# A change to a kernel

A Trainium2 kernel in Tile. Each change is traced through the code before it is run; then its result is given, and at the end why.

## The inputs

From the reference program:

~~~python
D_MODEL = 1024
BATCH = 1
SEQ = 256
DEPTH = 2
MLA_HEADS = 8
MLA_NOPE_DIM = 64
MLA_ROPE_DIM = 32
MLA_V_DIM = 64
MLA_Q_LORA = 256
MLA_KV_LORA = 128
ROPE_THETA = 10000.0
FOX_HEADS = 8
FOX_HEAD_DIM = 64
Q_BLOCK = 128
D_FF = 3584
N_EXPERTS = 8
TOP_K = 2
RMS_EPS = 1e-6
MLA_WIDTH = MLA_HEADS * MLA_V_DIM
FOX_WIDTH = FOX_HEADS * FOX_HEAD_DIM
MLA_QK_DIM = MLA_NOPE_DIM + MLA_ROPE_DIM
IN_WIDTHS = (MLA_Q_LORA, MLA_KV_LORA, MLA_ROPE_DIM, FOX_WIDTH, FOX_WIDTH, FOX_WIDTH, FOX_HEADS, D_MODEL, D_MODEL)
IN_COLS = sum(IN_WIDTHS)
N_DENSE = (DEPTH + 1) // 2
N_MOE = DEPTH // 2
kernel_name = "hybrid_mla_fox_gated_moe_adaln"
_drawn_inputs = setup_inputs
def setup_inputs(seed: int = 0) -> dict:
    key = jax.random.key(seed)
    ks = iter(jax.random.split(key, 40))
    def nrm(shape, scale):
        return jax.random.normal(next(ks), shape, jnp.float32) * scale
    def gain(shape):
        return 1.0 + nrm(shape, 0.02)
    x = nrm((BATCH, SEQ, D_MODEL), 1.0)
    c = nrm((BATCH, D_MODEL), 1.0)
    offsets = jax.random.randint(next(ks), (BATCH, 1), 0, 2048, dtype=jnp.int32)
    positions = offsets + jnp.arange(SEQ, dtype=jnp.int32)[None, :]
    return {
        "x": x,
        "c": c,
        "positions": positions,
        "ada_w": nrm((DEPTH, 2, D_MODEL, 3 * D_MODEL), 0.5 * D_MODEL ** -0.5),
        "ada_b": nrm((DEPTH, 2, 3 * D_MODEL), 0.02),
        "norm_mix_g": gain((DEPTH, D_MODEL)),
        "norm_ffn_g": gain((DEPTH, D_MODEL)),
        "w_in": nrm((DEPTH, D_MODEL, IN_COLS), D_MODEL ** -0.5),
        "b_forget": jax.random.uniform(next(ks), (DEPTH, FOX_HEADS), jnp.float32, 1.0, 4.0),
        "q_norm_g": gain((DEPTH, MLA_Q_LORA)),
        "w_uq": nrm((DEPTH, MLA_Q_LORA, MLA_HEADS * MLA_QK_DIM), MLA_Q_LORA ** -0.5),
        "kv_norm_g": gain((DEPTH, MLA_KV_LORA)),
        "w_ukv": nrm((DEPTH, MLA_KV_LORA, MLA_HEADS * (MLA_NOPE_DIM + MLA_V_DIM)), MLA_KV_LORA ** -0.5),
        "w_branch_mla": nrm((DEPTH, MLA_WIDTH, D_MODEL), MLA_WIDTH ** -0.5),
        "w_branch_fox": nrm((DEPTH, FOX_WIDTH, D_MODEL), FOX_WIDTH ** -0.5),
        "w_out": nrm((DEPTH, D_MODEL, D_MODEL), D_MODEL ** -0.5),
        "dense_w_gate": nrm((N_DENSE, D_MODEL, D_FF), D_MODEL ** -0.5),
        "dense_w_up": nrm((N_DENSE, D_MODEL, D_FF), D_MODEL ** -0.5),
        "dense_w_down": nrm((N_DENSE, D_FF, D_MODEL), D_FF ** -0.5),
        "moe_w_router": nrm((N_MOE, D_MODEL, N_EXPERTS), D_MODEL ** -0.5),
        "moe_w_gate": nrm((N_MOE, N_EXPERTS, D_MODEL, D_FF), D_MODEL ** -0.5),
        "moe_w_up": nrm((N_MOE, N_EXPERTS, D_MODEL, D_FF), D_MODEL ** -0.5),
        "moe_w_down": nrm((N_MOE, N_EXPERTS, D_FF, D_MODEL), D_FF ** -0.5),
        "final_norm_g": gain((D_MODEL,)),
    }
def setup_inputs(seed=0):
    import zlib
    import numpy as np
    out = dict(_drawn_inputs(seed))
    spreads = {}
    factors = {'norm_mix_g': 8.0,
     'norm_ffn_g': 3.563,
     'q_norm_g': 8.0,
     'kv_norm_g': 8.0,
     'final_norm_g': 2.908}
    for name, (base, spread) in spreads.items():
        noise = np.random.default_rng([zlib.crc32(name.encode()), seed]).standard_normal(out[name].shape)
        drawn = base * np.exp(spread * noise) if base else spread * noise
        out[name] = __import__('jax').numpy.asarray(drawn.astype(out[name].dtype))
    for name, factor in factors.items():
        out[name] = (out[name] * factor).astype(out[name].dtype)
    return out
~~~

## The kernel

This version passes the check below. Parts that the changes do not touch are left out, as marked.

~~~python
from contextlib import ExitStack, contextmanager
import concourse.bass as bass
import concourse.tile as tile
from concourse import mybir
from concourse._compat import with_exitstack
F32 = mybir.dt.float32
F32R = mybir.dt.float32r
BF16 = mybir.dt.bfloat16
I32 = mybir.dt.int32
AF = mybir.ActivationFunctionType
OP = mybir.AluOpType
AX = mybir.AxisListType
P = 128
D = 1024
KT = D // P
S = 256
NT = S // P
DEPTH = 2
H = 8
HD = 64
FF = 3584
NE = 8
EPS = 1e-6
NEG = -1e30
TWO_PI = 6.283185307179586
INV_FREQ = [1.0, 0.5623413324356079, 0.3162277638912201, 0.17782793939113617,
# ... lines 27 to 32 left out
MAGIC = 12582912.0
RAW_BUFS = 4
RAWX_BUFS = 7
GK = 3
FA = 1
PLACES = [["a", "b", "c", 0, 2, 4], [8, 10]]
GK0 = 3
WB = 8
WC = 0
MD = (2, 5)
LT = 3
HL_BUFS = 3
DBG = None
def dbg(name, ap):
    if DBG is not None:
        DBG(name, ap)
class Unit:
    def __init__(self, parts, zero=None):
        self.parts = parts
        self.zero = zero
class Work:
    def __init__(self, fn):
        self.fn = fn
# ... lines 56 to 64 left out
):
    nc = tc.nc
    PSUM = bass.MemoryType.PSUM
    cst = ctx.enter_context(tc.tile_pool(name="cst", bufs=1))
    wp = ctx.enter_context(tc.tile_pool(name="wp", bufs=1))
    sm = ctx.enter_context(tc.tile_pool(name="sm", bufs=2))
    ps = ctx.enter_context(tc.tile_pool(name="ps", bufs=1, space=PSUM))
    dr = ctx.enter_context(tc.tile_pool(name="dr", bufs=1, space=bass.MemoryType.DRAM))
    def pA():
        return ps.tile([P, 512], F32, tag="A", name="pA", bufs=4)
    def pB():
        return ps.tile([P, 512], F32, tag="B", name="pB", bufs=4)
# ... lines 77 to 80 left out
    ts = nc.vector.tensor_scalar
    ENG = mybir.EngineType
    NOSYNC = mybir.DependencyInfo(mybir.DependencyClass.NoSync, mybir.DependencyReason.DATA)
    @contextmanager
    def in_order(*engines):
        had = {i.name for i in nc.cur_bb.bb.instructions}
        yield
        last = {}
        for i in nc.cur_bb.bb.instructions:
            if i.name in had or i.engine not in engines:
                continue
            if i.engine in last:
                tc.add_manual_dep(i, last[i.engine].name, NOSYNC, reason="in_order")
            last[i.engine] = i
    def bcast_rows(ap, n):
        return bass.AP(tensor=ap.tensor, offset=ap.offset, ap=[[0, P]] + [list(d) for d in ap.ap][-n:])
    class Stream:
        def __init__(self):
            self.chunks = []
            self.items = []
            self.nd = 0
            self.ni = 0
            self.out = []
            self.popped = 0
            self.deferred = []
            self.slots = [(wp, "raw", RAW_BUFS)] * RAW_BUFS
            self.turn = 0
            self.held = []
            self.gates = []
        def chunk(self, loads, items):
            ch = {"loads": loads, "tile": None}
            self.chunks.append(ch)
            for k, it in enumerate(items):
                self.items.append((ch, it, k == len(items) - 1))
        def dma(self):
            if self.nd >= len(self.chunks):
                return
            ch = self.chunks[self.nd]
            self.nd += 1
            pool, tag, bufs = self.slots[self.turn % len(self.slots)]
            self.turn += 1
            t = pool.tile([P, 2048], F32, tag=tag, name="raw", bufs=bufs)
            ch["tile"] = t
            for dst, src in ch["loads"]:
                nc.sync.dma_start(dst(t), src)
        def prime(self):
            for _ in range(RAW_BUFS):
                self.dma()
        def widen(self, pool, n):
            k = self.turn % len(self.slots)
            self.slots = [(pool, "rawx", n)] * n + self.slots[k:] + self.slots[:k]
            self.turn = 0
            for _ in range(n):
                self.dma()
        def step(self, after=None):
            with ExitStack() as order:
                for ins in self.gates if after is None else after:
                    order.enter_context(tc.issue_after(ins))
                rest = self.step_()
            if after is not None:
                return rest
            with ExitStack() as order:
                for ins in self.gates:
                    order.enter_context(tc.issue_after(ins))
                rest()
        def step_(self):
# ... lines 147 to 151 left out
            else:
                hi = wp.tile([P, 2048], F32R, tag="hi", name="hi", bufs=HL_BUFS)
                lo = wp.tile([P, 2048], F32R, tag="lo", name="lo", bufs=HL_BUFS)
                if it.zero is not None:
                    nc.gpsimd.memset(it.zero(hi).bitcast(F32), 0.0)
                    nc.gpsimd.memset(it.zero(lo).bitcast(F32), 0.0)
                for dst, src in it.parts:
                    act(dst(hi), src(raw), AF.Copy)
                self.out.append((hi, lo))
            def rest():
                if not isinstance(it, Work):
                    for dst, src in it.parts:
                        tt(dst(lo), src(raw), dst(hi), op=OP.subtract)
                if last:
                    self.dma()
            return rest
        def run_deferred(self, force=False):
            rest = []
            for n, fn in self.deferred:
                if force or n <= 0:
                    fn()
                else:
                    rest.append((n - 1, fn))
            self.deferred = rest
        def defer(self, n, fn):
            self.deferred.append((n, fn))
        def hold(self, a, take, prod):
            self.held.append([a, take, None, prod])
        def late_pe(self):
            for h in self.held:
                h[2] = pA()
                h[3](h[2], h[0])
        def late_dve(self):
            for a, take, p, _ in self.held:
                take(p)
            self.held = []
        def pop(self):
            self.run_deferred()
            self.popped += 1
            while len(self.out) < self.popped + HL_BUFS - 1 and self.ni < len(self.items):
                self.step()
            return self.out[self.popped - 1]
    W = Stream()
    full = lambda n=2048: (lambda t: t[:, :n])
    grid = lambda n, k=KT, a=0, b=None: (
        lambda t: t[:, :k * n].rearrange("p (k f) -> p k f", f=n)[:, :, a:n if b is None else b])
    rows = lambda w: w.rearrange("(k p) f -> p k f", p=P)
    def chunk_ws(w, a, n=256):
        W.chunk([(grid(n, w.shape[0] // P), rows(w[:, a:a + n]))], [Unit([(full(w.shape[0] // P * n),) * 2])])
    def chunk_wm(w, a):
        for h in range(2):
            W.chunk([(grid(512, 4), rows(w[512 * h:512 * h + 512, a:a + 512]))], [Unit([(full(),) * 2])])
    def chunk_rows(w, r):
        for h in range(2):
            W.chunk([(grid(D, 2), rows(w[r + 256 * h:r + 256 * h + 256, :]))], [Unit([(full(),) * 2])])
    def chunk_in_a(l):
        chunk_ws(w_in[l], 0)
        raw_a = lambda a, b: grid(160, KT, a, b)
        raw_f = lambda t: t[:, KT * 160:KT * 168].rearrange("p (k f) -> p k f", f=8)
        dst = lambda a, b: grid(256, KT, a, b)
        parts = [(dst(0, 128), raw_a(0, 128)), (dst(128, 136), raw_f),
                 (dst(160, 176), raw_a(144, 160)), (dst(176, 192), raw_a(128, 144)),
                 (dst(192, 224), raw_a(128, 160)), (dst(224, 256), raw_a(128, 160))]
        W.chunk([(raw_a(0, 160), rows(w_in[l][:, 256:416])), (raw_f, rows(w_in[l][:, 1952:1960]))],
                [Unit(parts, zero=dst(136, 160))])
    def chunk_lora(l):
        raw_q = lambda a, b: (lambda t: t[:, :1536].rearrange("p (k h f) -> p k h f", k=2, h=H)[:, :, :, a:b])
        dst = lambda a, b: (lambda t: t[:].rearrange("p (k h f) -> p k h f", k=2, h=H)[:, :, :, a:b])
        W.chunk([(grid(768, 2), rows(w_uq[l]))],
                [Unit([(dst(0, 96), raw_q(0, 96)), (dst(96, 112), raw_q(80, 96)), (dst(112, 128), raw_q(64, 80))])])
        W.chunk([(full(1024), w_ukv[l])],
                [Unit([(lambda t, b=b: t[:, b * 512:b * 512 + 512].rearrange("p (h f) -> p h f", f=HD),
                        grid(P, H, b * HD, b * HD + HD)) for b in range(2)])])
    def chunk_ada(l, i, j, fn):
        for h in range(2):
            W.chunk([(grid(512, 4), rows(ada_w[l, i][512 * h:512 * h + 512, j * 512:j * 512 + 512]))],
                    [Work(lambda raw, h=h: fn(raw, h))])
    xp = ctx.enter_context(tc.tile_pool(name="xp", bufs=1))
    pre_cm = tc.tile_pool(name="pre", bufs=1, reuse_waits="tile")
    pre = pre_cm.__enter__()
    ini_cm = tc.tile_pool(name="ini", bufs=1)
    ini = ini_cm.__enter__()
    xs = ini.tile([P, NT, D], F32, name="xs")
    prm = ini.tile([P, P], F32, name="prm")
    prm2 = ini.tile([6, P], F32, name="prm2")
    cr = ini.tile([8, P], F32, name="cr")
    nc.sync.dma_start(cr, c.rearrange("o (b p) -> (o b) p", p=P))
    nc.sync.dma_start(xs, x[0].rearrange("(t p) d -> p t d", p=P))
    jp = pre.tile([P, P], I32, name="jp")
    nc.gpsimd.iota(jp, pattern=[[1, P]], base=0, channel_multiplier=-1)
    nc.gpsimd.dma_start(prm[0:96, :], ada_b.rearrange("l i (b p) -> (l i b) p", p=P))
    nc.gpsimd.dma_start(prm[96:112, :], norm_mix_g.rearrange("l (b p) -> (l b) p", p=P))
    nc.gpsimd.dma_start(prm[112:128, :], norm_ffn_g.rearrange("l (b p) -> (l b) p", p=P))
    nc.gpsimd.dma_start(prm2[0:4, :], q_norm_g.rearrange("l (b p) -> (l b) p", p=P))
    nc.gpsimd.dma_start(prm2[4:6, :], kv_norm_g)
    bfc = cst.tile([8, DEPTH], F32, name="bfc")
    nc.gpsimd.dma_start(bfc, b_forget.rearrange("l h -> h l"))
    posi = pre.tile([P, S], I32, name="posi")
    nc.gpsimd.dma_start(posi, bcast_rows(positions[0], 1))
    ident = cst.tile([P, P], F32, name="ident")
    ts(ident, jp, 0.0, None, op0=OP.is_equal)
    ones = cst.tile([P, P], F32, name="ones")
    nc.vector.memset(ones, 1.0)
    epsc = cst.tile([P, 1], F32, name="epsc")
    nc.vector.memset(epsc, EPS)
    mask3 = pre.tile([P, 3 * P], F32, name="mask3")
    nc.vector.memset(mask3[:, P:2 * P], 0.0)
    ts(mask3[:, 0:P], jp, 0.0, NEG, op0=OP.is_gt, op1=OP.mult)
    ts(mask3[:, 2 * P:], jp, 0.0, NEG, op0=OP.is_gt, op1=OP.mult)
    one8 = pre.tile([8, S], F32, name="one8")
    nc.vector.memset(one8, 1.0)
    invr = pre.tile([1, 8, 16], F32, name="invr")
    for j, v in enumerate(INV_FREQ):
        nc.gpsimd.memset(invr[:, :, j:j + 1], v)
    prmc = pre.tile([P, P], F32, name="prmc")
    prmc2 = pre.tile([P, 6], F32, name="prmc2")
    pt = pA()
    nc.tensor.transpose(pt[:, 0:8], cr, ident[:8, :8])
    sc = cst.tile([P, KT], F32, name="sc")
    act(sc, pt[:, 0:8], AF.Silu)
    mod = [[cst.tile([P, 24], F32, name=f"mod{l}{i}") for i in range(2)] for l in range(DEPTH)]
    gsc = [[cst.tile([P, KT], F32, name=f"gsc{l}{i}") for i in range(2)] for l in range(DEPTH)]
    gate_b = {}
    accs = {}
    def ada_acc(raw, h):
        w3 = grid(512, 4)(raw)
        if h == 0:
            accs[0] = sm.tile([P, 512], F32, tag="acc", name="acc")
        a = accs[0]
        for k in range(4):
            s_ = sc[:, 4 * h + k:4 * h + k + 1]
            if h == 0 and k == 0:
                ts(a, w3[:, k, :], s_, None, op0=OP.mult)
            else:
                stt(a, w3[:, k, :], s_, a, op0=OP.mult, op1=OP.add)
        return a
    def ada_sum(p, a, start=True):
        for b in range(4):
            mm(p[:, b:b + 1], a[:, b * P:b * P + P], ones[:, 0:1], start=start and b == 0, stop=b == 3,
               skip_group_check=True)
    def ada_cols(l, i, j, a):
        p = pA()
        ada_sum(p, a)
        ada_take(l, i, j, p)
    def ada_take(l, i, j, p):
        s = slice(4 * j, 4 * j + 4)
        pb = 24 * (2 * l + i)
        tt(mod[l][i][:, s], p[:, 0:4], prmc[:, pb + 4 * j:pb + 4 * j + 4], op=OP.add)
        if j in (2, 3):
            g0 = (96 if i == 0 else 112) + 8 * l + 4 * (j - 2)
            stt(gsc[l][i][:, 4 * (j - 2):4 * (j - 2) + 4], mod[l][i][:, s], 1.0, prmc[:, g0:g0 + 4],
                op0=OP.add, op1=OP.mult)
    def ada_first(l, i, j):
        def fn(raw, h):
            if h == 0:
                ada_acc(raw, h)
                return
            p = pA()
            w3 = grid(512, 4)(raw)
            for k in range(4):
                mm(p, sc[:, 4 + k:5 + k].to_broadcast([P, P]), w3[:, k, :], start=(k == 0), stop=False)
            mm(p, ones, accs[0], start=False, stop=True)
            cols = sm.tile([P, 4], F32, tag="cols", name="cols")
            for b in range(4):
                junk = pre.tile([P, P], F32, tag="junk", name="junk", bufs=2)
                stt(junk, p[:, b * P:b * P + P], 1.0, ident, op0=OP.mult, op1=OP.mult, accum_out=cols[:, b:b + 1])
            ada_take(l, i, j, cols)
        return fn
    def ada_fn(l, i, j):
        def fn(raw, h):
            a = ada_acc(raw, h)
            if h == 1:
                W.defer(2, lambda: ada_cols(l, i, j, a))
        return fn
    def ada_bcast_fn(l, i, j):
        def fn(raw, h):
            a = ada_acc(raw, h)
            def take(p):
                o = (j - 4) * 512
                tt(gate_b["g"][:, o:o + 512], p, gate_b["b"][:, o:o + 512], op=OP.add)
            if h == 1:
                W.hold(a, take, lambda p, a_: mm(p, ones, a_, start=True, stop=True))
        return fn
    for j in (2, 0):
        chunk_ada(0, 0, j, ada_first(0, 0, j))
    for l in range(DEPTH):
        early = [(l, 0, 4), (l, 0, 5)]
        rest = [(l, 1, j) for j in (2, 3, 0, 1)]
        early = (early + rest if l == 0 else rest + early)[6 - len(PLACES[l]):]
        def some(place):
            for e, at in zip(early, PLACES[l]):
                if at == place:
                    chunk_ada(*e, ada_fn(*e))
# ... lines 345 to 368 left out
        if l == 0:
# ... lines 370 to 372 left out
            for i in range(14):
                chunk_ws(dense_w_gate[0], i * 256)
                chunk_ws(dense_w_up[0], i * 256)
                if extra and i >= FA:
                    e = extra.pop(0)
                    chunk_ada(*e, ada_fn(*e) if len(extra) > 1 else ada_bcast_fn(*e))
                if (i >= 2 and i % 2 == 0) or i == 13:
                    chunk_rows(dense_w_down[0], (i - 2) // 2 * 512 if i < 13 else 6 * 512)
    last = None
    for e in range(NE):
        for j in range(7):
            chunk_wm(moe_w_gate[0, e], j * 512)
            chunk_wm(moe_w_up[0, e], j * 512)
            if last is not None:
                chunk_rows(moe_w_down[0, last[0]], last[1] * 512)
            last = (e, j)
    chunk_rows(moe_w_down[0, last[0]], last[1] * 512)
    W.prime()
    trig = pre.tile([P, 3, S], F32, name="trig")
    sgn = pre.tile([P, 1], F32, name="sgn")
    nc.vector.memset(sgn, 1.0)
    nc.vector.memset(sgn[64:80], -1.0)
    nc.vector.memset(sgn[96:112], -1.0)
    pt = pB()
    mm(pt[:, 0:2], invr[:].rearrange("o a b -> o (a b)"), ones[0:1, 0:2], start=True, stop=True)
    invc = pre.tile([P, 1], F32, name="invc")
    nc.vector.tensor_copy(invc, pt[:, 0:1])
    def rope_tables(pool):
        ang = pool.tile([P, S], F32, tag="yh0", name="ang")
        kk = pool.tile([P, S], F32, tag="yl0", name="kk")
        nc.vector.tensor_copy(kk, posi)
        ts(ang, kk, invc, None, op0=OP.mult)
        ts(kk, ang, 1.0 / TWO_PI, None, op0=OP.mult)
        ts(kk, kk, MAGIC, None, op0=OP.add)
        ts(kk, kk, -MAGIC, None, op0=OP.add)
        for cc in (C1, C2, C3):
            stt(ang, kk, -cc, ang, op0=OP.mult, op1=OP.add)
        ts(ang, ang, 3.1415925, -3.1415925, op0=OP.min, op1=OP.max)
        act(kk, ang, AF.Sin, scale=0.5)
        act(trig[:, 2, :], ang, AF.Sin)
        tt(kk, kk, kk, op=OP.mult)
        ts(trig[:, 0, :], kk, -2.0, 1.0, op0=OP.mult, op1=OP.add)
        ts(trig[:, 1, :], trig[:, 2, :], sgn, None, op0=OP.mult)
        nc.vector.tensor_copy(trig[64:96, 2, :], trig[64:96, 0, :])
        nc.vector.tensor_copy(trig[96:128, 2, :], trig[96:128, 1, :])
    xT = xp.tile([P, KT, S], F32, tag="xT", name="xT")
    for g in range(4):
        p = pA()
        for kk_ in range(2):
            for t in range(NT):
                k = 2 * g + kk_
                nc.tensor.transpose(p[:, kk_ * S + t * P:kk_ * S + t * P + P], xs[:, t, k * P:k * P + P], ident)
        nc.scalar.copy(xT[:, 2 * g:2 * g + 2, :], p)
    pt = pA()
    nc.tensor.transpose(pt[:, 0:128], prm, ident)
    nc.tensor.transpose(pt[:, 128:134], prm2, ident[:6, :6])
    nc.scalar.copy(prmc, pt[:, 0:128])
    nc.scalar.copy(prmc2, pt[:, 128:134])
    ini_cm.__exit__(None, None, None)
    hl_cm = tc.tile_pool(name="hl", bufs=1, reuse_waits="tile")
    hl = hl_cm.__enter__()
    class Sums:
        def __init__(self, direct):
            self.direct = direct
            self.t = None
            self.rest = []
        def add(self, k):
            sq = sm.tile([P, S], F32, tag="sq", name="sq", bufs=3)
            self.sq_ins = act(sq, xT[:, k, :], AF.Square).ins
            if k in self.direct:
                if k == self.direct[-1] and self.t is not None and k - 1 in self.direct:
                    self.part(self.t, False, False)
                    self.t = None
                self.part(sq, k == self.direct[0], k == self.direct[-1] and self.t is None)
            elif self.t is None:
                self.t = sq
            else:
                n = pre.tile([P, S], F32, tag="ssum", name="ssum", bufs=2)
                nc.gpsimd.tensor_tensor(n, self.t, sq, op=OP.add)
                self.t = n
        def part(self, sq, first, last):
            if first:
                self.p = pB()
            for t in range(NT):
                mm(self.p[:, 2 * t:2 * t + 2], sq[:, t * P:t * P + P], ones[:, 0:2], start=first and t == 0,
                   stop=last and t == NT - 1, skip_group_check=True)
    def warm(n):
        if n:
            p = pB()
            for _ in range(n):
                mm(p[:, 0:P], ones, ones, start=True, stop=True)
    def norm_of(sums, between=None, cols=True, busy=WB):
        with in_order(ENG.PE):
            if sums.t is not None:
                sums.part(sums.t, not sums.direct, True)
            p = sums.p
            warm(busy)
        if between is not None:
            between()
        v = sm.tile([P, NT, 3], F32, tag="nv", name="nv")
        y = sm.tile([P, NT, 5], F32, tag="ny", name="ny")
        yi = sm.tile([P, NT], I32, tag="nyi", name="nyi")
        w = sm.tile([P, NT], F32, tag="nw", name="nw")
        with in_order(ENG.DVE):
            ts(v[:, :, 0], p[:, 0:4:2], 1.0 / D, EPS, op0=OP.mult, op1=OP.add)
            ts(yi, v[:, :, 0].bitcast(I32), 1, None, op0=OP.logical_shift_right)
            for n in (1, 2):
                ts(v[:, :, n], v[:, :, 0], 0.25 ** n, None, op0=OP.mult)
            ts(y[:, :, 0].bitcast(I32), yi, -1.0, float(0x5f3759df), op0=OP.mult, op1=OP.add)
            for n in range(3):
                for t in range(NT):
                    c = y[:, t, n:n + 1]
                    stt(w[:, t:t + 1], c, c, v[:, t, n:n + 1], op0=OP.mult, op1=OP.mult)
                if n == 2:
                    ts(y[:, :, 4], y[:, :, 2], -0.125, None, op0=OP.mult)
                for t in range(NT):
                    c = y[:, t, 2 * n:2 * n + 1] if n == 2 else y[:, t, n:n + 1]
                    ts(y[:, t, n + 1:n + 2], w[:, t:t + 1], -3.0, c, op0=OP.add, op1=OP.mult)
        y = y[:, :, 3]
        if cols:
            with in_order(ENG.PE):
                for t in range(NT):
                    mm(p[:, S + t * P:S + t * P + P], y[:, t:t + 1].to_broadcast([P, P]), ident, start=True, stop=True)
                warm(WC)
        return y, p[:, S:2 * S]
    def rms_of(pool, pss, spans):
        w = spans[-1][1]
        v = pool.tile([P, 512], F32, tag="t1", name="rmv", bufs=1)
        r = pool.tile([P, 512], F32, tag="t0", name="rms", bufs=1)
        y = sm.tile([P, 512], F32, tag="acc", name="rmy")
        for a, b, n in spans:
            act(v[:, a:b], pss[:, a:b], AF.Identity, bias=epsc, scale=1.0 / n)
        act(r[:, :w], v[:, :w], AF.Ln)
        act(r[:, :w], r[:, :w], AF.Exp, scale=-0.5)
# ... lines 507 to 510 left out
    def modulate(l, i, pss):
        _, r = norm_of(pss, W.late_pe) if isinstance(pss, Sums) else pss
        hh = hl.tile([P, KT, S], F32R, tag="hh", name="hh")
        hL = hl.tile([P, KT, S], F32R, tag="hl", name="hL")
        us = {}
        def first(k):
            us[k] = sm.tile([P, S], F32, tag="u", name="u", bufs=2)
            stt(us[k], xT[:, k, :], gsc[l][i][:, k:k + 1], r, op0=OP.mult, op1=OP.mult)
        with in_order(ENG.DVE, ENG.Activation):
            first(0)
            for k in range(KT):
                a = act(hh[:, k, :], us[k], AF.Identity, bias=mod[l][i][:, k:k + 1])
                if k + 1 < KT:
                    first(k + 1)
                v = stt(hL[:, k, :], us[k], mod[l][i][:, k:k + 1], hh[:, k, :], op0=OP.add, op1=OP.subtract)
                if k == (GK if l + i else GK0):
                    W.gates = [a.ins, v.ins]
        W.late_dve()
        return hh, hL
    def ws3(o, wh, wl, xh, xl, start, stop, **kw):
        mm(o, wh, xh, start=start, stop=False, **kw)
        mm(o, wh, xl, start=False, stop=False, **kw)
        mm(o, wl, xh, start=False, stop=stop, **kw)
    def wm3(o, wh, wl, xh, xl, start, stop):
        mm(o, xh, wh, start=start, stop=False)
        mm(o, xh, wl, start=False, stop=False)
        mm(o, xl, wh, start=False, stop=stop)
    def unit_ws(o, u, xh, xl, kts=KT, n=256, m0=0):
        h3 = u[0][:, :kts * n].rearrange("p (k f) -> p k f", f=n)
        l3 = u[1][:, :kts * n].rearrange("p (k f) -> p k f", f=n)
        for m in range(2):
            f = slice((m0 + m) * P, (m0 + m) * P + P)
            for k in range(kts):
                ws3(o[:, m * S:m * S + S], h3[:, k, f], l3[:, k, f], xh[:, k, :], xl[:, k, :], k == 0, k == kts - 1)
    def two_ws(hh, hL):
        u = [W.pop() for _ in range(2)]
        p = [pA() for _ in range(2)]
        for k in range(KT):
            for i in range(2):
                h3, l3 = [a[:].rearrange("p (k f) -> p k f", f=256) for a in u[i]]
                for m in range(2):
                    f = slice(m * P, m * P + P)
                    ws3(p[i][:, m * S:m * S + S], h3[:, k, f], l3[:, k, f], hh[:, k, :], hL[:, k, :],
                        k == 0 and m == 0, k == KT - 1 and m == 1, skip_group_check=True)
        return p
    def mixer(l, pss, router=None):
        with tc.tile_pool(name=f"me{l}", bufs=1, reuse_waits="tile") as me, \
                tc.tile_pool(name=f"mx{l}", bufs=1, reuse_waits="tile") as mx, \
                tc.tile_pool(name=f"mw{l}", bufs=2, reuse_waits="tile") as mw:
            hh, hL = modulate(l, 0, pss)
            dbg(f"hh{l}", hh)
            dbg(f"hL{l}", hL)
# ... lines 563 to 565 left out
            lq = mx.tile([P, 3, S], F32, tag="yh1", name="lq")
            act(lq[:, 0:2, :], p0, AF.Square)
            act(lq[:, 2, :], p1[:, 0:S], AF.Square)
            kr = mx.tile([P, 3, S], F32, tag="yl1", name="kr")
            act(kr[64:96, 0, :], p1[32:64, S:2 * S], AF.Copy)
# ... lines 571 to 573 left out
            fz = me.tile([P, 4, S], F32, tag="vf", name="fz")
# ... lines 575 to 581 left out
            dcum = dr.tile([8, S], F32, name=f"dcum{l}")
            nc.gpsimd.dma_start(dcum, ncum)
            ncb = me.tile([P, H, S], F32, tag="ncb", name="ncb")
            nc.gpsimd.dma_start(ncb, dcum[:].rearrange("(o h) t -> o h t", o=1).to_broadcast([P, H, S]))
            fqT = me.tile([P, 4, S], F32, tag="fq", name="fqT")
            fkT = me.tile([P, 4, S], F32, tag="fk", name="fkT")
            def f_proj(dst, half, scale):
                p = pA()
                unit_ws(p, W.pop(), hh, hL)
                act(dst[:, 2 * half:2 * half + 2, :], p, AF.Copy, scale=scale)
# ... lines 592 to 598 left out
            lh = mx.tile([P, 3, S], F32R, tag="yh0", name="lh")
            ll = mx.tile([P, 3, S], F32R, tag="yl0", name="ll")
# ... lines 601 to 607 left out
            kT = mx.tile([P, H, S], F32, tag="kT", name="kT")
# ... lines 609 to 612 left out
            ncc = mx.tile([P, NT, 8], F32, tag="ncc", name="ncc")
# ... lines 614 to 616 left out
            qT = mx.tile([P, H, S], F32, tag="qT", name="qT")
# ... lines 618 to 640 left out
            vm = me.tile([P, NT, 512], F32, tag="vm", name="vm")
            vf = me.tile([P, NT, 512], F32, tag="vf", name="vf")
# ... lines 643 to 647 left out
            def d_table(h):
                dm = mw.tile([P, 3 * P], F32, tag="dm", name="dm")
                nc.gpsimd.tensor_scalar(dm[:, 0:P], ncb[:, h, 0:P], ncc[:, 0, h:h + 1], None, op0=OP.subtract)
                nc.gpsimd.tensor_scalar(dm[:, P:], ncb[:, h, :], ncc[:, 1, h:h + 1], None, op0=OP.subtract)
                nc.gpsimd.tensor_tensor(dm, dm, mask3, op=OP.add)
                return dm
            yh = {b: mx.tile([P, 4, S], F32R, tag=f"yh{b}", name="yh") for b in range(2)}
            yl = {b: mx.tile([P, 4, S], F32R, tag=f"yl{b}", name="yl") for b in range(2)}
            sg = {}
            st = {}
            def att_s(i):
# ... lines 659 to 669 left out
                pr_ = mw.tile([P, 3 * P], F32, tag="pr", name="pr", bufs=3)
                mx_ = mw.tile([P, 8], F32, tag="mx", name="mx", bufs=3)
# ... lines 672 to 682 left out
            def att_t(i):
                pr_ = st[i]
                p = pB()
                for a in range(3):
                    nc.tensor.transpose(p[:, a * P:a * P + P], pr_[:, a * P:a * P + P], ident)
                pt_ = mw.tile([P, 3 * P], F32, tag="pt", name="pt", bufs=2)
                nc.scalar.copy(pt_, p[:, 0:3 * P])
                st[i] = pt_
# ... lines 691 to 705 left out
            def filler():
# ... lines 707 to 718 left out
                for g in range(8):
                    p = pA()
                    unit_ws(p, W.pop(), hh, hL)
                    if g % 4 == 0:
                        sg[g // 4] = mx.tile([P, KT, S], F32, tag=("qT", "kT")[g // 4], name="sg")
# ... lines 724 to 753 left out
            mh = hl.tile([P, KT, S], F32R, tag="hh", name="mh")
            ml = hl.tile([P, KT, S], F32R, tag="hl", name="ml")
            for half in range(2):
# ... lines 757 to 763 left out
                for g in range(2):
                    m = 4 * half + 2 * g
                    t0 = mw.tile([P, 2, S], F32, tag="t0", name="t0", bufs=1)
                    t1 = mw.tile([P, 2, S], F32, tag="t1", name="t1", bufs=1)
# ... lines 768 to 784 left out
    def dense(pss):
        with tc.tile_pool(name="ff", bufs=2, reuse_waits="tile") as fp:
            hh, hL = modulate(0, 1, pss)
            yp = [pB() for _ in range(4)]
            def down(prev, u, first, last):
                ah, al = prev
                h3 = u[0][:].rearrange("p (a f) -> p a f", f=D)
                l3 = u[1][:].rearrange("p (a f) -> p a f", f=D)
                for a in range(2):
                    for m in range(KT):
                        o = yp[m // 2][:, (m % 2) * S:(m % 2) * S + S]
                        f = slice(m * P, m * P + P)
                        ws3(o, h3[:, a, f], l3[:, a, f], ah[:, a, :], al[:, a, :],
                            first and a == 0 and m % 2 == 0, last and a == 1 and m % 2 == 1, skip_group_check=True)
            q = []
            nd = 0
            for i in range(14):
# ... lines 802 to 806 left out
                sl = fp.tile([P, 512], F32, tag="sl", name="sl")
# ... lines 808 to 811 left out
                ah = fp.tile([P, 2, S], F32R, tag="ah", name="ah", bufs=4)
                al = fp.tile([P, 2, S], F32R, tag="al", name="al", bufs=4)
# ... lines 814 to 827 left out
    def moe(l, pss):
        with tc.tile_pool(name="ma", bufs=1, reuse_waits="tile") as ma, \
                tc.tile_pool(name="rx", bufs=1, reuse_waits="tile") as rx, \
                tc.tile_pool(name="mo", bufs=1, reuse_waits="tile") as mo, \
                tc.tile_pool(name="mv", bufs=2, reuse_waits="tile") as mv:
            W.widen(rx, RAWX_BUFS)
            h1 = mo.tile([P, NT, D], F32R, tag="h1", name="h1")
            h2 = mo.tile([P, NT, D], F32R, tag="h2", name="h2")
            XG = {}
            OHM = {}
            def onehot(e):
                oh = mv.tile([P, NT, 2 * P], F32R, tag="oh", name="oh")
                for t in range(NT):
                    for a in range(2):
                        ts(oh[:, t, a * P:a * P + P], slot, rank[:, t, e + a:e + a + 1], None, op0=OP.is_equal)
                OHM[e] = oh
            def modulated(p, xh, xl, k, n):
                v = sm.tile([P, S], F32, tag="sq", name="gv", bufs=3)
                g_, s_ = gsc[l][1][:, k:k + 1], mod[l][1][:, k:k + 1]
                if k in MD:
                    ts(v[:, 0:n], p, g_, s_, op0=OP.mult, op1=OP.add)
                else:
                    act(v[:, 0:n], p, AF.Identity, scale=g_, bias=s_)
                i1 = act(xh[:, k, 0:n], v[:, 0:n], AF.Copy)
                i2 = tt(xl[:, k, 0:n], v[:, 0:n], xh[:, k, 0:n], op=OP.subtract)
                return [i1.ins, i2.ins]
            def gather(e, ks=range(KT)):
                oh = OHM[e]
                if e not in XG:
                    XG[e] = [mv.tile([P, KT, 2 * P], F32R, tag=n, name=n, bufs=1) for n in ("xh", "xl")]
# ... lines 858 to 867 left out
            def proj(p, e, ahead=()):
                xh, xl = XG[e - e % 2]
                o = (e % 2) * P
                for half in range(2):
                    u = W.pop()
                    for k in range(4):
                        kk2 = 4 * half + k
                        wm3(p, u[0][:, k * 512:k * 512 + 512], u[1][:, k * 512:k * 512 + 512],
                            xh[:, kk2, o:o + P], xl[:, kk2, o:o + P], kk2 == 0, kk2 == KT - 1)
                        if kk2 < len(ahead):
                            W.gates = ahead[kk2]()
            xp_ = {}
            def split1(t, g):
                act(h1[:, t, g * 512:g * 512 + 512], xp_[t, g], AF.Copy, scale=rc[:, t:t + 1])
            def split2(t, g):
                o = slice(g * 512, g * 512 + 512)
                stt(h2[:, t, o], xp_[t, g], rc[:, t:t + 1], h1[:, t, o], op0=OP.mult, op1=OP.subtract)
            def between():
                rest.append(W.step([pss.sq_ins]))
                for k in (6, 7):
                    router(k)
                lgs = sm.tile([P, S], F32, tag="u", name="lgs", bufs=2)
                nc.scalar.copy(lgs[0:8], pl[0:8, 0:S])
                for t in range(NT):
                    for g in range(2):
                        p = pA()
                        for k in range(4):
                            nc.tensor.transpose(p[:, k * P:k * P + P], xT[:, 4 * g + k, t * P:t * P + P], ident)
                        xp_[t, g] = p
                    nc.tensor.transpose(pt[:, 8 * t:8 * t + 8], lgs[0:8, t * P:t * P + P], ident[:8, :8])
# ... lines 898 to 900 left out
            L = mo.tile([P, NT, NE], F32, tag="L", name="L")
            with in_order(ENG.PE, ENG.Activation, ENG.DVE):
# ... lines 903 to 908 left out
                x2 = xp.tile([P, NT, D], F32, tag="xT", name="x2")
                def keep(t, g):
                    nc.scalar.copy(x2[:, t, g * 512:g * 512 + 512], xp_[t, g])
# ... lines 912 to 925 left out
            OHT = {}
            def onehot_t(e):
                oh = OHM[e - e % 2]
                a = e % 2
                p = pB()
                for t in range(NT):
                    mm(p[:, t * P:t * P + P], oh[:, t, a * P:a * P + P], idr, start=True, stop=True)
                o = mv.tile([P, S], F32R, tag="oht", name="oht")
                act(o, p[:, 0:S], AF.Copy)
                OHT[e] = o
            def gated(y, g):
                f = slice(g * 512, g * 512 + 512)
                yh = ma.tile([P, 512], F32R, tag="yh", name="yh")
                yl = ma.tile([P, 512], F32R, tag="yl", name="yl")
                v = sm.tile([P, 512], F32, tag="acc", name="yg")
                tt(v, y, gate_b["g"][:, f], op=OP.mult)
                act(yh, v, AF.Copy)
                tt(yl, v, yh, op=OP.subtract)
                return yh, yl
            def scatter(e, o, y):
                for g in range(2):
                    yh, yl = gated(y[g], g)
                    for t in range(NT):
                        f = slice(g * 512, g * 512 + 512)
                        p = pB()
                        mm(p, o[:, t * P:t * P + P], yh, start=True, stop=False)
                        mm(p, o[:, t * P:t * P + P], yl, start=False, stop=True)
                        stt(x2[:, t, f], p, comb[:, t, e:e + 1], x2[:, t, f], op0=OP.mult, op1=OP.add)
            Y = {}
            def trans(a, tags=("ath", "atl")):
                p = pB()
                for k in range(4):
                    nc.tensor.transpose(p[:, k * P:k * P + P], a[:, k * P:k * P + P], ident)
                ah, al = [mv.tile([P, KT, 2 * P] if n[0] == "x" else [P, 4, P], F32R, tag=n, name=n, bufs=1)[:, 0:4, 0:P]
                          for n in tags]
                act(ah, p, AF.Copy)
                tt(al, p[:].rearrange("p (a s) -> p a s", a=4), ah, op=OP.subtract)
                return ah, al
            def down(e, j, at):
                ah, al = at
                if j == 0:
                    Y[e] = [pB() for _ in range(2)]
                for half in range(2):
                    u = W.pop()
                    for k in range(2):
                        f = 2 * half + k
                        for g in range(2):
                            w0 = k * D + g * 512
                            wm3(Y[e][g], u[0][:, w0:w0 + 512], u[1][:, w0:w0 + 512], ah[:, f, :], al[:, f, :],
                                j == 0 and f == 0, j == 6 and f == 3)
# ... lines 976 to 982 left out
            for e in range(NE):
                for j in range(7):
# ... lines 985 to 990 left out
                    sl = sm.tile([P, 512], F32, tag="acc", name="sl")
# ... lines 992 to 1012 left out
            gfin = rx.tile([P, 2048], F32, tag="rawx", name="gfin", bufs=RAWX_BUFS)[:, 0:D]
# ... lines 1014 to 1017 left out
            fs = mo.tile([P, NT, 4], F32, tag="fs", name="fs")
            junk = [ma.tile([P, 512], F32, tag=n, name=n) for n in ("yh", "yl")]
# ... lines 1020 to 1037 left out
    rank = cst.tile([P, NT, NE], F32, name="rank")
    comb = cst.tile([P, NT, NE], F32, name="comb")
    ovf = cst.tile([1, 1], I32, name="ovf")
    slot = cst.tile([P, P], F32, name="slot")
    nc.gpsimd.iota(slot, pattern=[[1, P]], base=0, channel_multiplier=0, allow_small_or_imprecise_dtypes=True)
    before = cst.tile([P, NT, NE, NE], F32, name="before")
    nc.gpsimd.iota(before, pattern=[[0, NT], [-1, NE], [1, NE]], base=0, channel_multiplier=0,
                   allow_small_or_imprecise_dtypes=True)
    ts(before, before, 0.0, 1.0, op0=OP.is_ge, op1=OP.add)
    idr = cst.tile([P, P], F32R, name="idr")
    nc.scalar.activation(idr, ident, AF.Copy)
    tri = cst.tile([P, P], BF16, name="tri")
    ts(tri, jp, 0.0, None, op0=OP.is_gt)
    onb = cst.tile([P, P], BF16, name="onb")
    nc.vector.memset(onb, 1.0)
    wr = cst.tile([P, KT, NE], F32, name="wr")
    tb = cst.tile([P, NE], F32, name="tb")
    gate_b["g"] = cst.tile([P, D], F32, name="gateb")
    gate_b["b"] = gate_b["g"]
    def routing(mo, L, p):
        tag = lambda n, w=NE, dt=F32: mo.tile([P, NT, w], dt, tag=n, name=n)
        four = lambda n: sm.tile([P, NT, NE, NE], F32, tag="sq", name=n, bufs=3)
# ... lines 1060 to 1065 left out
        tt(gt, gt, before, op=OP.is_ge)
# ... lines 1067 to 1069 left out
        ts(msk, n, 2.0, None, op0=OP.is_lt)
# ... lines 1071 to 1076 left out
        most = mo.tile([P, 1], F32, tag="most", name="most")
        ts(a, msk, -1000.0, 1000.0, op0=OP.mult, op1=OP.add)
        def finish():
            tt(rank, a, p[:, 0:16].rearrange("p (t e) -> p t e", t=NT), op=OP.add)
            nc.vector.tensor_reduce(most, p[:, 16:24], axis=AX.X, op=OP.max)
        def weigh():
            m = tag("rm", 2)
            bc = lambda i: m[:, :, i:i + 1].to_broadcast([P, NT, NE])
            nc.vector.tensor_reduce(m[:, :, 0:1], L, axis=AX.X, op=OP.max)
            tt(comb, L, bc(0), op=OP.subtract)
            act(comb, comb, AF.Exp)
            tt(comb, comb, msk, op=OP.mult)
            nc.vector.tensor_reduce(m[:, :, 1:2], comb, axis=AX.X, op=OP.add)
            nc.vector.reciprocal(m[:, :, 1:2], m[:, :, 1:2])
            tt(comb, comb, bc(1), op=OP.mult)
            nc.vector.tensor_copy(ovf, most[0:1])
        return finish, weigh
    def overflow(mo, mv, h1, h2, modulated, scatter):
        cnt = nc.values_load(ovf[0:1, 0:1], min_val=0, max_val=S)
        with tc.If(cnt > P):
            with tc.For_i(0, NE, 1) as i:
# ... lines 1098 to 1100 left out
                def weights(src, k):
                    t = wp.tile([P, 2048], F32, tag="raw", name="raw", bufs=RAW_BUFS)
                    nc.sync.dma_start(t[:].rearrange("p (k f) -> p k f", k=k), rows(src))
                    hi = wp.tile([P, 2048], F32R, tag="hi", name="hi", bufs=HL_BUFS)
                    lo = wp.tile([P, 2048], F32R, tag="lo", name="lo", bufs=HL_BUFS)
                    act(hi, t, AF.Copy)
                    tt(lo, t, hi, op=OP.subtract)
                    return hi, lo
                oh = mv.tile([P, NT, 2 * P], F32R, tag="oh", name="oh")
                rk = mo.tile([P, NT], F32, tag="rk", name="rk")
                ts(rk, rank[:, :, 0], float(P), None, op0=OP.subtract)
                for t in range(NT):
                    ts(oh[:, t, 0:P], slot, rk[:, t:t + 1], None, op0=OP.is_equal)
                xh = mv.tile([P, KT, 2 * P], F32R, tag="xh", name="xh", bufs=1)
                xl = mv.tile([P, KT, 2 * P], F32R, tag="xl", name="xl", bufs=1)
                for g in range(4):
                    p = pB()
                    for a in range(2):
                        k = 2 * g + a
# ... lines 1120 to 1125 left out
                    for a in range(2):
                        modulated(p[:, a * S:a * S + P], xh, xl, 2 * g + a, P)
                p = pB()
                for t in range(NT):
                    mm(p[:, t * P:t * P + P], oh[:, t, 0:P], idr, start=True, stop=True)
                oht = mv.tile([P, S], F32R, tag="oht", name="oht")
                act(oht, p[:, 0:S], AF.Copy)
                y = [pB() for _ in range(2)]
                for j in range(7):
                    gu = []
                    for w in (wg, wu):
                        p = pA()
                        for half in range(2):
                            u = weights(w[512 * half:512 * half + 512, j * 512:j * 512 + 512], 4)
# ... lines 1140 to 1144 left out
                    sl = sm.tile([P, 512], F32, tag="acc", name="sl")
                    act(sl, gu[0], AF.Silu)
                    tt(sl, sl, gu[1], op=OP.mult)
                    p = pB()
                    for k in range(4):
                        nc.tensor.transpose(p[:, k * P:k * P + P], sl[:, k * P:k * P + P], ident)
                    ah = mv.tile([P, 4, P], F32R, tag="ath", name="ath", bufs=1)
                    al = mv.tile([P, 4, P], F32R, tag="atl", name="atl", bufs=1)
# ... lines 1153 to 1164 left out
                for tab in (rank, comb):
                    mvd = mo.tile([P, NT, NE], F32, tag="mvd", name="mvd")
                    nc.vector.tensor_copy(mvd[:, :, 0:NE - 1], tab[:, :, 1:NE])
                    nc.vector.tensor_copy(tab[:, :, 0:NE - 1], mvd[:, :, 0:NE - 1])
    pss = Sums(range(KT))
    for k in range(KT):
        pss.add(k)
    pss = norm_of(pss, busy=0)
    for _ in range(10):
        W.step()
    dbg("xT0", xT)
    dbg("mod00", mod[0][0][:, 0:16])
    dbg("gsc00", gsc[0][0])
    pss = mixer(0, pss)
    dbg("xT1", xT)
    with tc.issue_after(W.gates[0]):
        nc.scalar.dma_start(wr, moe_w_router[0].rearrange("(k p) e -> p k e", p=P))
    with tc.issue_after(W.gates[0]):
        nc.scalar.dma_start(gate_b["g"], bcast_rows(ada_b[1, 1, 2 * D:3 * D], 1))
    pss = dense(pss)
    dbg("xT2", xT)
    rl = []
    def router(k):
        if k == 0:
            rl.append(pB())
            for n in range(KT):
                mm(rl[0][:, S + 16:S + 24], mod[1][1][:, n:n + 1].to_broadcast([P, P]), wr[:, n, :], start=(n == 0),
                   stop=(n == KT - 1))
            nc.vector.tensor_copy(tb, rl[0][:, S + 16:S + 24])
        u = sm.tile([P, S], F32, tag="u", name="u", bufs=2)
        ts(u, xT[:, k, :], gsc[1][1][:, k:k + 1], None, op0=OP.mult)
        mm(rl[0][0:8, 0:S], wr[:, k, :], u, start=(k == 0), stop=(k == KT - 1))
    pss = mixer(1, pss, router)
    dbg("xT3", xT)
    hl_cm.__exit__(None, None, None)
    pre_cm.__exit__(None, None, None)
    moe(1, pss)
_INS = ['x', 'c', 'positions', 'ada_w', 'ada_b', 'norm_mix_g', 'norm_ffn_g', 'w_in', 'b_forget', 'q_norm_g', 'w_uq',
        'kv_norm_g', 'w_ukv', 'w_branch_mla', 'w_branch_fox', 'w_out', 'dense_w_gate', 'dense_w_up', 'dense_w_down',
        'moe_w_router', 'moe_w_gate', 'moe_w_up', 'moe_w_down', 'final_norm_g']
_OUTS = [((1, 256, 1024), 'float32')]
def kernel(**inputs):
# ... lines 1207 to 1213 left out
    for name in _INS:
        a = _np.ascontiguousarray(inputs[name])
        arrays[f"in_{name}_dram"] = a
        args.append(nc.dram_tensor(f"in_{name}_dram", a.shape, _mybir.dt.from_np(a.dtype), kind="ExternalInput").ap())
    for i, (shape, dtype) in enumerate(_OUTS):
        dt = _mybir.dt.from_np(_np.dtype(dtype))
        args.append(nc.dram_tensor(f"out_{i}_dram", shape, dt, kind="ExternalOutput").ap())
    with _tile.TileContext(nc) as tc:
        trunk(tc, *args)
    r = _run(nc, [arrays], core_ids=[0])
# ... lines 1224 to 1226 left out
~~~

## The check

Each version is built for the chip and then run in the instruction-level simulator with its race detector on. The run must end, and the outputs must be finite and agree with the reference within bounds. A version can fail by a data race, a semaphore race, a deadlock, NaN or inf, wrong values, a read of memory that it has not written, or a refusal by the build. The simulator fills memory that was never written with NaN and refuses most reads of bytes that still belong to an earlier tile. Tile gives a tile its slot at its first write; tiles of one tag take their slots in the order in which the code first writes them, while other ready work may be reordered; a deadlock over slots is found when the kernel is built.

## Change 1, to the kernel above

~~~diff
--- before.py
+++ after.py
@@ -237,11 +237,11 @@
     cr = ini.tile([8, P], F32, name="cr")
     nc.sync.dma_start(cr, c.rearrange("o (b p) -> (o b) p", p=P))
     nc.sync.dma_start(xs, x[0].rearrange("(t p) d -> p t d", p=P))
+    nc.scalar.dma_start(prm[0:96, :], ada_b.rearrange("l i (b p) -> (l i b) p", p=P))
+    nc.scalar.dma_start(prm[96:112, :], norm_mix_g.rearrange("l (b p) -> (l b) p", p=P))
+    nc.scalar.dma_start(prm[112:128, :], norm_ffn_g.rearrange("l (b p) -> (l b) p", p=P))
     jp = pre.tile([P, P], I32, name="jp")
     nc.gpsimd.iota(jp, pattern=[[1, P]], base=0, channel_multiplier=-1)
-    nc.gpsimd.dma_start(prm[0:96, :], ada_b.rearrange("l i (b p) -> (l i b) p", p=P))
-    nc.gpsimd.dma_start(prm[96:112, :], norm_mix_g.rearrange("l (b p) -> (l b) p", p=P))
-    nc.gpsimd.dma_start(prm[112:128, :], norm_ffn_g.rearrange("l (b p) -> (l b) p", p=P))
     nc.gpsimd.dma_start(prm2[0:4, :], q_norm_g.rearrange("l (b p) -> (l b) p", p=P))
     nc.gpsimd.dma_start(prm2[4:6, :], kv_norm_g)
     bfc = cst.tile([8, DEPTH], F32, name="bfc")
@@ -423,14 +423,9 @@
                 k = 2 * g + kk_
                 nc.tensor.transpose(p[:, kk_ * S + t * P:kk_ * S + t * P + P], xs[:, t, k * P:k * P + P], ident)
         nc.scalar.copy(xT[:, 2 * g:2 * g + 2, :], p)
-    pt = pA()
-    nc.tensor.transpose(pt[:, 0:128], prm, ident)
-    nc.tensor.transpose(pt[:, 128:134], prm2, ident[:6, :6])
-    nc.scalar.copy(prmc, pt[:, 0:128])
-    nc.scalar.copy(prmc2, pt[:, 128:134])
-    ini_cm.__exit__(None, None, None)
-    hl_cm = tc.tile_pool(name="hl", bufs=1, reuse_waits="tile")
-    hl = hl_cm.__enter__()
+    sums = sm.tile([P, NT], F32, tag="xsum", name="xsum", bufs=1)
+    for t in range(NT):
+        act(xs[:, t, :], xs[:, t, :], AF.Square, accum_out=sums[:, t:t + 1])
     class Sums:
         def __init__(self, direct):
             self.direct = direct
@@ -461,12 +456,16 @@
             p = pB()
             for _ in range(n):
                 mm(p[:, 0:P], ones, ones, start=True, stop=True)
-    def norm_of(sums, between=None, cols=True, busy=WB):
-        with in_order(ENG.PE):
-            if sums.t is not None:
-                sums.part(sums.t, not sums.direct, True)
-            p = sums.p
-            warm(busy)
+    def norm_of(sums, between=None, cols=True, first=None):
+        if first is None:
+            with in_order(ENG.PE):
+                if sums.t is not None:
+                    sums.part(sums.t, not sums.direct, True)
+                p = sums.p
+                warm(WB)
+            first = p[:, 0:4:2]
+        else:
+            p = pB()
         if between is not None:
             between()
         v = sm.tile([P, NT, 3], F32, tag="nv", name="nv")
@@ -474,7 +473,7 @@
         yi = sm.tile([P, NT], I32, tag="nyi", name="nyi")
         w = sm.tile([P, NT], F32, tag="nw", name="nw")
         with in_order(ENG.DVE):
-            ts(v[:, :, 0], p[:, 0:4:2], 1.0 / D, EPS, op0=OP.mult, op1=OP.add)
+            ts(v[:, :, 0], first, 1.0 / D, EPS, op0=OP.mult, op1=OP.add)
             ts(yi, v[:, :, 0].bitcast(I32), 1, None, op0=OP.logical_shift_right)
             for n in (1, 2):
                 ts(v[:, :, n], v[:, :, 0], 0.25 ** n, None, op0=OP.mult)
@@ -1166,12 +1165,19 @@
                     mvd = mo.tile([P, NT, NE], F32, tag="mvd", name="mvd")
                     nc.vector.tensor_copy(mvd[:, :, 0:NE - 1], tab[:, :, 1:NE])
                     nc.vector.tensor_copy(tab[:, :, 0:NE - 1], mvd[:, :, 0:NE - 1])
-    pss = Sums(range(KT))
-    for k in range(KT):
-        pss.add(k)
-    pss = norm_of(pss, busy=0)
-    for _ in range(10):
+    pss = norm_of(None, first=sums)
+    for n in range(10):
         W.step()
+        if n == 0:
+            pt = pA()
+            nc.tensor.transpose(pt[:, 0:128], prm, ident)
+            nc.scalar.copy(prmc, pt[:, 0:128])
+    pt = pA()
+    nc.tensor.transpose(pt[:, 128:134], prm2, ident[:6, :6])
+    nc.scalar.copy(prmc2, pt[:, 128:134])
+    ini_cm.__exit__(None, None, None)
+    hl_cm = tc.tile_pool(name="hl", bufs=1, reuse_waits="tile")
+    hl = hl_cm.__enter__()
     dbg("xT0", xT)
     dbg("mod00", mod[0][0][:, 0:16])
     dbg("gsc00", gsc[0][0])
~~~

### Trace

1. The diff, hunk by hunk.
- Hunk 1: the three loads into `prm` (rows 0:96, 96:112, 112:128) move from the GpSimd queue to the ScalarE queue. `prm2` stays on GpSimd.
- Hunk 2: removes the `prm`/`prm2` transposes, the `prmc`/`prmc2` copies, the close of `ini` and the open of `hl`. Adds `sums` ([P,2] fp32, pool `sm`, tag "xsum") and two in-place Square activations on `xs` with `accum_out`.
- Hunk 3: `norm_of` gains `first`. With `first` given it takes a fresh `pB()`.
- Hunk 4: `v[:, :, 0]` reads `first`.
- Hunk 5: the first `Sums` is dropped. The `prm` transpose and the `prmc` copy follow `W.step()` number 0. The `prm2` transpose, the `ini` close and the `hl` open follow the ten steps.

2. Loads into `prm`. Both sides are fp32 plain copies with no cast or accumulate, the two features the Trainium skill, "DMA: Bandwidth & Descriptors", ties to the GpSimd queue. ada_b holds 2·2·3072/128 = 96 rows, and each norm gain holds 2·1024/128 = 16 rows. The sum 96+16+16 = 128 covers `prm` with disjoint ranges. The reader is a transpose of the whole tile, and Tile tracks it against all three writes. These loads are legal on the new queue.

3. In-place square of `xs`. Is `xs` destroyed before it is read?
- The 16 transposes `nc.tensor.transpose(..., xs[:, t, k * P:k * P + P], ident)` stand earlier in the code. The activation's write is a WAR on them, and Tile turns it into a wait.
- No printed line reads `xs` afterwards.
- Input and output use the same access pattern.
- `sums[:, 0:1]` and `sums[:, 1:2]` are both written, covering [P,2].
- Partition p of `xs[:, t, :]` is token t·128+p, with 1024 features along the free dimension. The old `p[:, 2t]` held the same per-token sum, from `sq[:, t*P:t*P+P]` against `ones`.
- The shape of `sums` matches `v[:, :, 0]`, [P,2].

The values agree with the old path.

4. `norm_of(None, first=sums)`. The else branch never touches the `None` argument. `p = pB()` is first written by `mm(p[:, S + t * P:...], ..., start=True, stop=True)` at columns 256:384 and 384:512. The second start clears the written-bits of the bank but not its data, and nothing accumulates there. The returned `p[:, S:2 * S]` is fully written. In `modulate`, `isinstance(pss, Sums)` is false for this tuple, so `r` comes straight from it. Later calls with a `Sums` get `warm(WB)`, equal to the old default. The `norm_of` call inside `moe` is left out, so whether it passes `busy=` is not seen.

5. The order of the first stream items. The chunks are queued by `for j in (2, 0): chunk_ada(0, 0, j, ada_first(0, 0, j))`, before any other. `chunk_ada` makes two chunks, h = 0 and h = 1, with one `Work` item each. The items are therefore:
- item 0: (j=2, h=0)
- item 1: (j=2, h=1)
- item 2: (j=0, h=0)
- item 3: (j=0, h=1)

The head of `step_` is left out. Its printed part handles one `it` per call: one `hi`/`lo` pair, one `last`.

6. Who writes `prmc` before its first read? The reader is `ada_take`: `tt(mod[l][i][:, s], p[:, 0:4], prmc[:, pb + 4 * j:pb + 4 * j + 4], op=OP.add)`, plus the `gsc` line for j in (2, 3).
- n=0: item 0 runs `ada_acc(raw, h)` and returns. It reads `sc` and `raw` and writes `acc`, and does not touch `prmc`. Then the transpose into `pt[:, 0:128]` and `nc.scalar.copy(prmc, pt[:, 0:128])` write all 128 columns.
- n=1: item 1 calls `ada_take(0, 0, 2, cols)`. With pb = 0 it reads `prmc[:, 8:12]`, and with g0 = 96 it reads `prmc[:, 96:100]`. Both reads follow the copy in code order.
- n=3: item 3 reads `prmc[:, 0:4]`.
- n=4 to 9: whatever these items are, they come after the write.

The line `if n == 0:` puts the write exactly one step ahead of the first reader, and that placement closes the question.

7. Who writes `prmc2` before its first read? It is now written after step 9. No printed function reachable from a `Work` item (`ada_first`, `ada_fn`, `ada_take`) names it. It holds the q and kv norm gains, and the mixer starts after the copy. Columns 128:134 of the fresh `pt` are written by the transpose and only those are read.

8. PSUM tag "A", 4 slots. The order of first writes is: the `cr` transpose, four `xT` tiles, the `prm` tile (n=0), the `ada_first` tiles (n=1, n=3), any further ones up to n=9, then the `prm2` tile.
- The `prm` tile is the sixth. It needs a slot freed by an `xT` copy on ScalarE, which depends only on `xs` and `ident`.
- It is released by its own copy, which needs only the transpose.
- The n=1 tile is released by the four `stt(junk, ...)` reads. These do not need `prmc`, because `ada_take` reads `cols` in SBUF.
- The `prm2` tile needs a DMA and one freed slot.

No release waits on a later tile of the tag.

9. PSUM tag "B". Before the change, one tile held both the sums and the broadcast `r`. Now one tile holds `r` alone. The live count is unchanged.

10. Pool lifetimes and space. `ini` now closes after the ten steps.
- The pools used in between are `sm`, `pre`, `wp`, `ps` and `cst`, all opened earlier. Nesting stays last-in first-out: `ini` closes, then `hl` opens, before `mixer` asks for `hh`.
- `hl` is looked up by closure at call time, after its assignment.
- `ini` holds `xs` 8192 B plus three tiles of 512 B per partition. `hl` holds two 8192 B tags and opens only once `ini` has closed, so they are never live together.
- If `hl` takes the bytes of `ini`, the first writes of `hh`/`hL` must follow the `prm2` transpose and the squares. All of these precede the open in code and wait on nothing from the mixer.
- Growth is one 8-byte tag in `sm`, plus padding. The total cannot be formed from the printed lines.

11. Removed waits and new neighbours.
- The eight Squares of `xT` and 16 matmuls are gone. `modulate` still reads `xT[:, k, :]` under its own dependency on the copies.
- The tag "sq" loses eight early tiles, which only frees slots.
- On ScalarE, the DMA issues sit ahead of the Silu and wait for nothing computed.
- The squares wait on TensorE transposes, the last of which wait for an "A" slot freed by a ScalarE read earlier in code (the Silu on the `cr` tile or an `xT` copy). None of those reads needs a square, so no cycle forms.
- The VectorE chain in `in_order(ENG.DVE)` starts from `sums`, a cross-engine read that Tile guards.

12. Weighing. No fault follows from the printed lines. The riskiest new access is the read of `prmc[:, 8:12]` and `prmc[:, 96:100]` at step n=1. It is closed by `nc.scalar.copy(prmc, pt[:, 0:128])` under `if n == 0:`, since item 0 returns before `ada_take`. Next comes the in-place overwrite of `xs`, closed by the transposes standing before it. The remaining doubt lies in the small SBUF growth and the left-out `norm_of` call. The forecast is a pass.

Verdict before the run: it passes the check (chance of passing: 80 in 100).

### Result

The version passed the check.

## Why change 1 passed

A near version read memory that it had not written, or went out of bounds:

~~~text
RuntimeError: Attempt to read data for sbuf tensor prmc_124 (id: 19) accessed memory that's uninitialized
~~~

From that version to this one:

~~~diff
--- before.py
+++ after.py
@@ -1169,5 +1169,5 @@
     for n in range(10):
         W.step()
-        if n == 1:
+        if n == 0:
             pt = pA()
             nc.tensor.transpose(pt[:, 0:128], prm, ident)
~~~

The most fragile place is the write of `prmc`, now moved inside the loop over `W.step()`. The rule comes from the code and the message: the copy into `prmc` must stand in the code before the first step that reaches `ada_take`.

`for j in (2, 0): chunk_ada(0, 0, j, ada_first(0, 0, j))` queues the first items. Item 0 (j=2, h=0) calls `ada_acc` and returns without touching `prmc`. Item 1 (h=1) ends in `ada_take(l, i, j, cols)`, which reads `prmc[:, 8:12]` (pb = 0) and `prmc[:, 96:100]` (g0 = 96).

Under `if n == 0:`, the line `nc.scalar.copy(prmc, pt[:, 0:128])` comes after item 0 and before item 1, so Tile makes the read wait for the write.

The near version has `if n == 1:`. There `W.step()` runs item 1 first and the copy follows it. Tile tracks dependencies in code order, so the read has no writer to wait for, and the simulator reports `prmc_124` as uninitialized. The message does not name the reader; it is likely the `tt` in `ada_take` on columns 8:12. In the original kernel the copy stood before every `W.step()`.

On a chip (not run), the near version would carry whatever those bytes held into `mod` and `gsc`.

The trace in hindsight. Step 6 decided it: item 0 returns before `ada_take`, and `if n == 0:` places the copy ahead of the reads at n=1. The near version's failure on `prmc` confirms that ordering.

Step 5 rested on the left-out head of `step_` for one item per call; the pass at n=0 and the failure at n=1 agree with it. Step 4 could not see the `norm_of` call in `moe`, step 7 did not see the readers of `prmc2`, and step 10 could not form the SBUF total. The build and the simulator run settle these three doubts for this version.

To carry over. When a setup write is moved in among calls that run queued work, list the queued items in order, find the first one that reads the tile, and check that the write stands in the code before that call.
